# A change to a kernel

A Trainium2 kernel in Tile. Each change is traced through the code before it is run; then its result is given, and at the end why.

## The inputs

From the reference program:

~~~python
D_MODEL = 1024
BATCH = 1
SEQ = 128
DEPTH = 1
DEC_BATCH = 1
DEC_SEQ = 1024
PAST_LEN = 128
GRID_W = 64
HEAD_DIM = 64
D_A = D_MODEL
N_HEADS_A = D_A // HEAD_DIM
D_B = D_MODEL // 2
POOL_WINDOWS = (2, 4, 8, 16)
POOL_GROUPS = 4
POOL_GROUP_DIM = D_B // POOL_GROUPS
LORA_W = 64
LORA_A = 64
LORA_G = 128
D_FF = 2816
N_MOD = 9
SHIFT_W = 3 * D_A + 2 * LORA_W + 2 * LORA_A + LORA_G
MIX_IN = SHIFT_W + D_B + 2 * D_MODEL
ALPHA = (2 * DEPTH) ** 0.25
BETA = (8 * DEPTH) ** -0.25
LN_EPS = 1e-5
GN_EPS = 64e-5
kernel_name = 'hybrid_rwkv7_pool_diffusion_step'
_drawn_inputs = setup_inputs
def setup_inputs(seed: int = 0) -> dict:
    key = jax.random.key(seed)
    ks = jax.random.split(key, 32)
    f32 = jnp.float32
    nrm = lambda k, shape, scale: jax.random.normal(k, shape, f32) * scale
    return {
        'x_prompt': nrm(ks[0], (BATCH, SEQ, D_MODEL), 1.0),
        'x_sample': nrm(ks[1], (DEC_BATCH, DEC_SEQ, D_MODEL), 1.0),
        'c': nrm(ks[2], (DEC_BATCH, D_MODEL), 1.0),
        'state_rwkv': nrm(ks[3], (DEC_BATCH, DEPTH, 2, N_HEADS_A, HEAD_DIM, HEAD_DIM), 0.5),
        'c_ctx': nrm(ks[4], (D_MODEL,), 1.0),
        'w_mod': nrm(ks[5], (DEPTH, D_MODEL, N_MOD * D_MODEL), D_MODEL ** -0.5),
        'b_mod': nrm(ks[6], (DEPTH, N_MOD * D_MODEL), 0.01),
        'ln_g': 1.0 + nrm(ks[7], (DEPTH, 3, D_MODEL), 0.05),
        'ln_b': nrm(ks[8], (DEPTH, 3, D_MODEL), 0.02),
        'ffn_in': nrm(ks[9], (DEPTH, 2, D_MODEL, 2 * D_FF), D_MODEL ** -0.5),
        'ffn_out': nrm(ks[10], (DEPTH, 2, D_FF, D_MODEL), BETA * D_FF ** -0.5),
        'w_mix_in': nrm(ks[11], (DEPTH, D_MODEL, MIX_IN), D_MODEL ** -0.5),
        'mu_shift': jax.random.uniform(ks[12], (DEPTH, SHIFT_W), f32),
        'w0': nrm(ks[13], (DEPTH, 2, D_A), 0.5),
        'w_up': nrm(ks[14], (DEPTH, 2, LORA_W, D_A), LORA_W ** -0.5),
        'a0': nrm(ks[15], (DEPTH, 2, D_A), 0.5),
        'a_up': nrm(ks[16], (DEPTH, 2, LORA_A, D_A), LORA_A ** -0.5),
        'g_up': nrm(ks[17], (DEPTH, LORA_G, D_A), LORA_G ** -0.5),
        'k_k': 0.85 + nrm(ks[18], (DEPTH, D_A), 0.05),
        'k_a': 1.0 + nrm(ks[19], (DEPTH, D_A), 0.05),
        'r_k': nrm(ks[20], (DEPTH, N_HEADS_A, HEAD_DIM), 0.1),
        'lnx_g': 1.0 + nrm(ks[21], (DEPTH, D_A), 0.05),
        'lnx_b': nrm(ks[22], (DEPTH, D_A), 0.02),
        'w_o_rwkv': nrm(ks[23], (DEPTH, D_A, D_MODEL), BETA * D_A ** -0.5),
        'w_pool': nrm(ks[24], (DEPTH, POOL_GROUPS, POOL_GROUP_DIM, POOL_GROUP_DIM), POOL_GROUP_DIM ** -0.5),
        'pool_scale': 1.0 + nrm(ks[25], (DEPTH, D_B), 0.05),
        'w_o_pool': nrm(ks[26], (DEPTH, D_B, D_MODEL), BETA * D_B ** -0.5),
        'w_out': nrm(ks[27], (DEPTH, D_MODEL, D_MODEL), BETA * D_MODEL ** -0.5),
    }
def setup_inputs(seed=0):
    import zlib
    import numpy as np
    out = dict(_drawn_inputs(seed))
    spreads = {}
    factors = {'state_rwkv': 8.0, 'b_mod': 3.043, 'lnx_g': 25.742, 'lnx_b': 64.0, 'pool_scale': 8.0}
    for name, (base, spread) in spreads.items():
        noise = np.random.default_rng([zlib.crc32(name.encode()), seed]).standard_normal(out[name].shape)
        drawn = base * np.exp(spread * noise) if base else spread * noise
        out[name] = __import__('jax').numpy.asarray(drawn.astype(out[name].dtype))
    for name, factor in factors.items():
        out[name] = (out[name] * factor).astype(out[name].dtype)
    return out
~~~

## The kernel

This version passes the check below. Parts that the changes do not touch are left out, as marked.

~~~python
import math
from contextlib import ExitStack
import concourse.bass as bass
import concourse.tile as tile
from concourse import mybir
from concourse._compat import with_exitstack
F32 = mybir.dt.float32
F32R = mybir.dt.float32r
AF = mybir.ActivationFunctionType
ALU = mybir.AluOpType
AX = mybir.AxisListType
PSUM = bass.MemoryType.PSUM
DRAM = bass.MemoryType.DRAM
P = 128
TAIL = 4
MODS = 3
EARLY = 8
# ... lines 18 to 23 stand in the diff
KT = 8
# ... lines 25 to 30 stand in the diff
NFF = 22
H = 16
NP = 8
NSHIFT = 27
ALPHA = 2.0 ** 0.25
LN_EPS = 1e-5
GN_EPS = 64e-5
# ... lines 38 to 48 left out
def tile_step(ctx: ExitStack, tc: tile.TileContext, I: dict, O: dict):
    nc = tc.nc
    V, A, G, S, PE = nc.vector, nc.scalar, nc.gpsimd, nc.sync, nc.tensor
    cpool = ctx.enter_context(tc.tile_pool(name="cpool", bufs=1))
    dram = ctx.enter_context(tc.tile_pool(name="scr", bufs=1, space=DRAM))
# ... lines 54 to 57 left out
    ident, ones, bd = cst[:, 0, :], cst[:, 1, :], cst[:, 2, :]
    eps_ln = cpool.tile([P, 1], F32, name="eps_ln")
    G.memset(eps_ln, LN_EPS)
    half = cpool.tile([P, 8], F32, name="half")
    G.memset(half, -0.5)
    lna = cpool.tile([P, 2, 16], F32, name="lna")
    for i, nm in enumerate(("ln_g", "ln_b")):
# ... lines 65 to 68 left out
    V.tensor_scalar(hb0, par[:, PO["w0"]:PO["w0"] + 32], 0.5, None, ALU.mult)
    oka = cpool.tile([P, 8], F32, name="oka")
    V.tensor_scalar(oka, par[:, PO["k_a"]:PO["k_a"] + 8], -1.0, 1.0, ALU.mult, ALU.add)
    def pcol(name, i):
        return par[:, PO[name] + i:PO[name] + i + 1]
    def mcol(i, kt, seg):
        return mod[:, i * 8 + kt, seg:seg + 1]
    x1_d = [dram.tile([P, KT, BN], F32, name=f"x1_{b}") for b in range(NB)]
# ... lines 77 to 79 left out
    gab_d = [[dram.tile([P, 2, BN], F32, name=f"gab_{n}_{b}") for b in range(NB)] for n in range(8)]
    y_d = [[[dram.tile([P, 512], F32, name=f"y_{d}_{hb}_{t}") for t in range(9)] for hb in range(2)] for d in range(2)]
    yn_d = [[dram.tile([P, 4, BN], F32, name=f"yn_{hb}_{b}") for b in range(NB)] for hb in range(2)]
    qd_d = [[[dram.tile([2, 4, 6, 2, 32, 32], F32, name=f"qd_{d}_{hb}_{b}") for b in range(NB)] for hb in range(2)] for d in range(2)]
    nd_d = [[[dram.tile([32, 4, 6, 2, 32], F32, name=f"nd_{d}_{hb}_{b}") for b in range(NB)] for hb in range(2)] for d in range(2)]
    wi_d = [dram.tile([P, 16, 64], F32, name=f"wi_{u}") for u in range(18)]
    h2_d = [[dram.tile([P, KT, BN], F32, name=f"h2_{b}_{i}") for i in range(2)] for b in range(NB)]
    u_d = [dram.tile([P, T], F32, name=f"u_{g}") for g in range(4)]
    pin_d = [dram.tile([P, T], F32, name=f"pin_{g}") for g in range(4)]
# ... lines 89 to 95 stand in the diff
            look = self.look if look is None else look
            while len(self.got) < min(len(self.units), i + 1 + look):
# ... lines 98 to 106 stand in the diff
                self.got.append((h, l))
            return self.got[i]
    def mm3(ps, pairs, first=True, last=True):
        n = len(pairs)
        for k, (wh, wl, xh, xl) in enumerate(pairs):
            PE.matmul(ps, wh, xh, start=first and k == 0, stop=False)
            PE.matmul(ps, wh, xl, start=False, stop=False)
            PE.matmul(ps, wl, xh, start=False, stop=last and k == n - 1)
    def w3(w, kt):
        return w[:, kt * P:(kt + 1) * P]
    def split(t, hb, lb, kt, eng):
# ... lines 118 to 133 stand in the diff
            mp = self.psum.tile([P, 512], F32, name="lnm", tag="aux")
            PE.matmul(mp[:, :BN], ones, self.sum, start=True, stop=True)
            ms = self.t("lnms")
            A.copy(ms, mp[:, :BN])
            sq = [None, None]
            for kt in range(KT):
                if kt % 2:
                    G.tensor_tensor(acc[:, kt, :], acc[:, kt, :], ms, ALU.subtract)
                else:
                    V.tensor_tensor(acc[:, kt, :], acc[:, kt, :], mp[:, :BN], ALU.subtract)
                q = self.t("lnt")
                A.activation(q, acc[:, kt, :], AF.Square)
                if kt < 2:
                    sq[kt] = q
                else:
                    V.tensor_tensor(sq[kt % 2], sq[kt % 2], q, ALU.add)
            V.tensor_tensor(sq[0], sq[0], sq[1], ALU.add)
# ... lines 151 to 161 stand in the diff
                V.tensor_tensor(a, a, rs, ALU.mult)
                if hs is not None:
                    t = self.t("lnh")
                    for s0, s1, g in SEGS[b]:
                        A.activation(t[:, s0:s1], a[:, s0:s1], AF.Identity, bias=lnh[:, li, 1, kt, g:g + 1], scale=lnh[:, li, 0, kt, g:g + 1])
                    split(t, hs[0], hs[1], kt, V if kt % 4 == 3 else G)
                    if kt % 2:
                        V.tensor_scalar(a, a, lna[:, 0, li * 8 + kt:li * 8 + kt + 1], lna[:, 1, li * 8 + kt:li * 8 + kt + 1], ALU.mult, ALU.add)
                    else:
                        A.activation(a, a, AF.Identity, bias=lna[:, 1, li * 8 + kt:li * 8 + kt + 1], scale=lna[:, 0, li * 8 + kt:li * 8 + kt + 1])
                elif kt % 2:
                    V.tensor_scalar(a, a, pcol("ln_g", li * 8 + kt), pcol("ln_b", li * 8 + kt), ALU.mult, ALU.add)
                else:
# ... lines 175 to 186 stand in the diff
            for b in bs:
                gs[j, b] = t
        def gate(j, b, pg, pu):
            sg = tpl.tile([P, BN], F32, name="sg", tag="t", bufs=nt)
            A.activation(sg, pg[:, :BN], AF.Silu)
            lastv[0] = V.tensor_tensor(sg, sg, pu[:, :BN], ALU.mult)
            sl = slice(b * BN, (b + 1) * BN)
# ... lines 194 to 199 stand in the diff
                tick()
            gate(j, b, *pp)
        def out(js, ws, b, nm=None):
            sl = slice(b * BN, (b + 1) * BN)
            for n in range(8):
                po = psum.tile([P, 512], F32, name="po", tag="mm")
                mm3(po[:, :BN], [(w3(w[0], n), w3(w[1], n), gs[j, b][0][:, sl], gs[j, b][1][:, sl]) for j, w in zip(js, ws)])
                for s0, s1, g in SEGS[b]:
                    lastv[0] = V.scalar_tensor_tensor(accs[b][:, n, s0:s1], po[:, s0:s1], modh[:, gate_i // 4, n, g:g + 1],
# ... lines 209 to 214 stand in the diff
        else:
            ops = [("k", 0, None), ("g", 1, order_b)]
        nxt = 2
        for j in range(0, M, 2):
            if nxt < M:
                ops.append(("g", nxt, order_b))
                nxt += 1
            else:
                ops.append(("g", M, order_b[:1]))
# ... lines 224 to 238 left out
        for kind, j, _ in ops:
# ... lines 240 to 244 left out
        def emit(i):
# ... lines 246 to 259 left out
            if kind == "g":
                gtiles(j, order_b if j < M else bs)
                kept[j] = (a, c)
                for b in bs:
                    if hook is not None:
                        hook()
                    gu(j, a, c, b)
            elif kind == "o":
                for b in bs:
                    if hook is not None:
                        hook()
                    out((j, j + 1), (a, c), b)
# ... lines 272 to 279 stand in the diff
        with tc.manual_schedule(engines={PE.engine}):
            for i in range(nmain, len(ops)):
                emit(i)
# ... lines 283 to 296 stand in the diff
        m = mod[:, i * 8:i * 8 + 8, :]
        V.tensor_tensor(m, part[:, :, :, 0], part[:, :, :, 1], ALU.add)
        V.tensor_tensor(m, m, par[:, PO["b_mod"] + i * 8:PO["b_mod"] + i * 8 + 8].unsqueeze(2).broadcast_to([P, 8, 2]), ALU.add)
        if i in (4, 7):
            li = i // 3 - 1
            V.tensor_scalar(mod1, m, 1.0, None, ALU.add)
            bc = lambda nm: par[:, PO[nm] + li * 8:PO[nm] + li * 8 + 8].unsqueeze(2).broadcast_to([P, 8, 2])
            V.tensor_tensor(lnh[:, li, 0], mod1, bc("ln_g"), ALU.mult)
            V.tensor_tensor(lnh[:, li, 1], mod1, bc("ln_b"), ALU.mult)
            V.tensor_tensor(lnh[:, li, 1], lnh[:, li, 1], mod[:, i * 8 - 8:i * 8, :], ALU.add)
        if i in (2, 8):
            V.tensor_scalar(modh[:, i // 4], m, 0.5, None, ALU.mult)
        yield
    def pool(name, bufs=1, side="left", psum=False):
        kw = dict(space=PSUM) if psum else dict(side=side)
        return tc.tile_pool(name=name, bufs=bufs, reuse_waits="tile", **kw)
# ... lines 313 to 325 stand in the diff
            return w, pad, pad[:, 195:195 + 1040].rearrange("p (r c) -> p r c", c=65)
        def proj(self, it, b, hs):
            w, pad, grid = it
            ps = self.psum.tile([P, 512], F32, name="pm", tag="mm")
            gemm(ps, w, hs, b)
            if b == 0:
                A.copy(pad[:, 1:129], ps[:, 0:128])
                A.copy(grid[:, 0:4, 0:64], ps[:, 128:384].rearrange("p (r c) -> p r c", c=64))
# ... lines 334 to 346 stand in the diff
            G.tensor_tensor(sh[:, 0:128], sh[:, 0:128], pad[:, 1:129], ALU.subtract)
            G.tensor_tensor(s3, s3, grid[:, :, 0:64], ALU.subtract)
# ... lines 349 to 448 stand in the diff
            dn = {}
            for i, nm in enumerate(("w", "a")):
                dn[nm] = [mpool.tile([P, T], F32R, name=f"{nm}d{d}") for d in range(2)]
                for d in range(2):
                    S.dma_start(dn[nm][d].bitcast(F32), dn_d[2 * i + d])
            for p in range(NP):
                rkv = []
                for i in range(3):
                    t = rkv0.pop() if rkv0 else pl.tile([P, T], F32, name="rkv", tag="rkv", bufs=4)
# ... lines 458 to 466 stand in the diff
                V.tensor_copy(lwh, lw)
                V.tensor_tensor(lwl, lw, lwh.bitcast(F32), ALU.subtract)
                kkf = pl.tile([P, T], F32, name="kkf", tag="kkf", bufs=1)
                A.activation(kkf, rkv[1], AF.Copy, scale=pcol("k_k", p))
                sq = pl.tile([P, T], F32, name="sq", tag="sq", bufs=1)
                A.activation(sq, kkf, AF.Square)
                for b in range(NB):
                    sl = slice(b * BN, (b + 1) * BN)
                    ps = paux.tile([P, 512], F32, name="pn", tag="aux")
# ... lines 476 to 478 left out
                for b in range(NB):
# ... lines 480 to 493 left out
                    ps = paux.tile([P, 512], F32, name="pv", tag="aux")
# ... lines 495 to 500 left out
                    th = {}
# ... lines 502 to 504 left out
                            ps = paux.tile([P, 512], F32, name="pl", tag="aux")
# ... lines 506 to 512 left out
                    for d in range(2):
# ... lines 514 to 526 left out
                        end = cur[:, :, 63] if d == 0 else cur[:, :, 0]
# ... lines 528 to 542 left out
                    for e in range(2):
                        es = slice(e * 64, e * 64 + 64)
                        for cc in range(6):
                            for d, (ak, al, be) in enumerate(aks):
                                PE.matmul(pq[e][d * 64:d * 64 + 64, cc, :], ak[es, cc, be:be + 64], ak[es, cc, al:al + 64], start=True, stop=True)
                    Qs = pl.tile([P, 6, 2, 64], F32, name="Qs", tag="Qs", bufs=1)
                    for e in range(2):
                        A.copy(Qs[:, :, e, :], pq[e])
                    for d in range(2):
                        for hf in range(2):
                            p0 = d * 64 + hf * 32
                            S.dma_start(qd_d[d][p // 4][b][hf, p % 4].rearrange("c e s t -> s (c e) t"),
# ... lines 555 to 565 stand in the diff
        svctx = ExitStack()
        sv = svctx.enter_context(pool("sv"))
        def chunk0(u, d):
            j = u % 9
            if d == 0 or j == 0:
                return 2 * j
# ... lines 572 to 574 left out
        def solve(i, pps):
# ... lines 576 to 578 left out
            for k in range(2):
                u = 2 * i + k
                for d in range(2):
                    c0 = chunk0(u, d)
                    cb, cc, hb = c0 // 6, c0 % 6, u // 9
# ... lines 584 to 599 left out
            W = Wb[0]
# ... lines 601 to 610 left out
            for k in range(2):
                ks = slice(16 * k, 16 * k + 16)
                pm = pps.tile([P, 16, 32], F32, name="ph", tag=TAGP[0])
# ... lines 614 to 618 left out
                pm = pps.tile([P, 16, 32], F32, name="ph", tag=TAGP[0])
                for n in range(16 * k, 16 * k + 16):
                    PE.matmul(pm[0:32, n % 16, :], Mt[32:64, n, :], W[32:64, n, 32:64], start=True, stop=True)
                    PE.matmul(pm[96:128, n % 16, :], Mt[64:96, n, :], W[64:96, n, 0:32], start=True, stop=True)
                A.mul(W[0:32, ks, 32:64], pm[0:32], -1.0)
                A.mul(W[96:128, ks, 0:32], pm[96:128], -1.0)
                S.dma_start(wi_d[2 * i + k], W[:, ks])
        TAGP = ["aux"]
        with pool("m2") as pl:
            solve(0, paux)
# ... lines 629 to 635 stand in the diff
            for g, w in enumerate(WINDOWS):
                hw = w // 2
                base = (hw, TC + 3 * hw)
                invc = pl.tile([P, T], F32, name="invc", tag="invc", bufs=1)
                S.dma_start(invc, I["invc"][g].unsqueeze(0).broadcast_to([P, T]))
                pp = pl.tile([P, T + 32], F32, name="pp", tag="pp", bufs=2)
                G.memset(pp[:, 0:hw], 0.0)
                G.memset(pp[:, hw + TC:TC + 3 * hw], 0.0)
                G.memset(pp[:, T + 3 * hw:T + 4 * hw], 0.0)
                S.dma_start(pp[:, hw:hw + TC], pin_d[g][:, 0:TC])
                S.dma_start(pp[:, TC + 3 * hw:T + 3 * hw], pin_d[g][:, TC:])
                n, st, src = T + 4 * hw, 1, pp
                while st < w:
                    n -= st
                    dst = pl.tile([P, T + 32], F32, name="ws", tag="ws", bufs=3)
                    G.tensor_tensor(dst[:, :n], src[:, :n], src[:, st:st + n], ALU.add)
                    src = dst
                    st *= 2
                for o, ln, bs in ((0, TC, base[0]), (TC, T - TC, base[1])):
                    m = src[:, bs - hw:bs - hw + ln]
# ... lines 656 to 661 stand in the diff
    sgctx = ExitStack()
    gwpool = sgctx.enter_context(pool("gw", side="right"))
    sg = sgctx.enter_context(pool("sg", side="right"))
    gunits = []
    for b in range(NB):
        gunits += [(mix[31 + n], D) for n in range(EARLY, 8)]
        gunits.append((I["w_pool"].rearrange("p g c -> p (g c)"), 512))
        for n in range(8):
            gunits += [(mix[39 + n], D), (I["w_op"][n // 2][:, n % 2 * 512:n % 2 * 512 + 512], 512)]
    BO = (1, 0, 2)
    GW = Weights(gwpool, gunits, look=1, raw=2, hl=2, eng="p")
    def steps3(ps, trip, first=True, last=True):
        n = len(trip)
        for k, (wh, wl, xh, xl) in enumerate(trip):
# ... lines 676 to 681 left out
    def filler(psG):
        u = 0
        for b in range(NB):
# ... lines 685 to 688 left out
            def proj():
                ps = psG.tile([P, 512], F32, name="pm", tag="mm")
                w = GW.get(u)
                yield from steps3(ps[:, :BN], [(w3(w[0], i), w3(w[1], i), hh[0][:, i, :], hh[1][:, i, :]) for i in range(KT)])
                gt = sg.tile([P, BN], F32, name="gt", tag="gt", bufs=3)
                A.activation(gt, ps[:, :BN], AF.Sigmoid)
                return gt
# ... lines 696 to 721 left out
    with pool("s1") as pl, pool("spa", 2, psum=True) as psA, pool("spx", 2, psum=True) as psX, \
# ... lines 723 to 750 left out
        def slot(d, s):
            return s % 2 if d == 0 else 1 - s % 2
        def load(u):
            hb, q, cs = steps[2 * u]
            c = ctxs[u] = {"ak": {}, "LM": {}, "KBT": {}}
            for d in range(2):
                c0 = cs[d] // 2 * 2
                vh = slice(64, 128) if d == 0 else slice(0, 64)
                r0 = (c0 % 6) * 64
                S.dma_start(vus[d][u % 2][vh].rearrange("p k h v -> p k (h v)"),
                            vt_d[c0 // 6][r0:r0 + 128, 512 * hb:512 * hb + 512].rearrange("(k t) c -> t k c", k=2))
            c["W"] = pl.tile([P, 4, 2, 2, 64], F32, name="W", tag="W", bufs=2)
            S.dma_start(c["W"].rearrange("p a k e t -> p (a k e) t"), wi_d[u])
# ... lines 764 to 796 left out
        def main(s):
# ... lines 798 to 801 left out
            W = [c["W"][:, :, m[d]] for d in range(2)]
# ... lines 803 to 831 left out
            for d in range(2):
                Sc, Sb = states[q, d]
                sp = psM.tile([P, 4, 64], F32, name="sp", tag="m")
# ... lines 835 to 862 left out
        def group_norm(hb, tt):
# ... lines 864 to 882 left out
            vr = gn.tile([P, 8], F32, name="gvr", tag="gvr", bufs=2)
# ... lines 884 to 912 left out
        for _ in range(AHEAD):
# ... lines 914 to 934 left out
        for _ in fl:
# ... lines 936 to 938 left out
    with pool("e1", 9) as bpool, pool("et") as et, pool("ep", 6, psum=True) as psum, pool("ea", 2, psum=True) as paux:
        def blk(nm, dt=F32R):
            return bpool.tile([P, KT, BN], dt, name=nm, tag="blk")
        ys, ms, accs, hs = {}, {}, {}, {}
        gu = [0]
        pwctx = ExitStack()
        wpool = pwctx.enter_context(pool("pw", side="right"))
        pun = []
        W = Weights(wpool, pun, look=2, raw=2, hl=4, eng="pv")
        ectx = ExitStack()
        pl = ectx.enter_context(pool("e2"))
# ... lines 950 to 968 left out
                    ps = psum.tile([P, 512], F32, name="pm", tag="mm")
# ... lines 970 to 972 left out
        def w_o(b, at=None, mid=None):
            ms[b] = mh, ml = blk("mh"), blk("ml")
            for n in range(8):
# ... lines 976 to 979 left out
                ps = psum.tile([P, 512], F32, name="pm", tag="mm")
                gemm(ps, nextw(), ys, b)
                t = pl.tile([P, BN], F32, name="mt", tag="uf", bufs=2)
                V.tensor_tensor(t, gt[:, 0, :], ps[:, :BN], ALU.mult)
                G.tensor_tensor(t, t, gt[:, 1, :], ALU.add)
                split(t, mh, ml, n, G)
                tick()
        def w_out(b):
# ... lines 988 to 994 stand in the diff
                for s0, s1, g in SEGS[b]:
# ... lines 996 to 1003 stand in the diff
            pun += g_up + wo[:5] + g_up + wo[5:] + wo[:3] + g_up + wo[3:] + wt + wo + wt + wt
            yg(BO[0])
            w_o(BO[0], 5, BO[1])
            w_o(BO[1], 3, BO[2])
            w_out(BO[0])
            w_o(BO[2])
            w_out(BO[1])
            w_out(BO[2])
# ... lines 1012 to 1018 stand in the diff
        gctx.close()
def _constants(np):
    f = np.float32
    cst = np.zeros((P, 3, P), f)
    cst[:, 0] = np.eye(P, dtype=f)
    cst[:, 1] = 1.0 / D
# ... lines 1025 to 1047 left out
            inv[g, o:o + n] = (1.0 / cnt).astype(f)
    return {"cst": cst, "rmask": rm.reshape(P, 2, BN), "smask": sm, "invc": inv, "id32": idm}
def _layout(np, inputs):
    q = {k: np.asarray(v) for k, v in inputs.items()}
    c = np.ascontiguousarray
    a = {}
    x = np.concatenate([q["x_prompt"][0], q["x_sample"][0]], 0)
# ... lines 1055 to 1061 stand in the diff
    tiled = lambda w: c(w.reshape(w.shape[0] // P, P, w.shape[1] // P, P).transpose(2, 1, 0, 3).reshape(w.shape[1] // P, P, w.shape[0]))
    a["w_mix"] = tiled(q["w_mix_in"][0])
    a["w_o"] = tiled(q["w_o_rwkv"][0])
    a["w_out"] = tiled(q["w_out"][0])
    a["w_op"] = c(tiled(q["w_o_pool"][0]).reshape(4, 2, P, 512).transpose(0, 2, 1, 3).reshape(4, P, D))
    a["w_pool"] = c(q["w_pool"][0].transpose(1, 0, 2))
    up = np.stack([q["w_up"][0].reshape(P, D), q["a_up"][0].reshape(P, D)])
    up = up.reshape(2, 2, 64, NP, P).transpose(3, 2, 0, 1, 4).reshape(NP, 64, 4, P)
# ... lines 1070 to 1096 left out
~~~

## The check

Each version is built for the chip and then run in the instruction-level simulator with its race detector on. The run must end, and the outputs must be finite and agree with the reference within bounds. A version can fail by a data race, a semaphore race, a deadlock, NaN or inf, wrong values, a read of memory that it has not written, or a refusal by the build. The simulator fills memory that was never written with NaN and refuses most reads of bytes that still belong to an earlier tile. Tile gives a tile its slot at its first write; tiles of one tag take their slots in the order in which the code first writes them, while other ready work may be reordered; a deadlock over slots is found when the kernel is built.

## Change 1, to the kernel above

~~~diff
--- before.py
+++ after.py
@@ -18,6 +18,8 @@
 AHEAD = 60
 SPREAD = (7, 7, 12)
 GAP = 3
+GAPR = 2
+PER = 1
 TENG = "pv"
 EW = 128 + 1040
 D = 1024
@@ -25,6 +27,7 @@
 T = 1152
 TC = 128
 BN = 384
+PADW = 1300
 NB = 3
 CH = 64
 NCHUNK = T // CH
@@ -89,7 +92,8 @@
     dn_d = [dram.tile([P, T], F32, name=f"dn_{i}") for i in range(4)]
     gd_d = dram.tile([P, T], F32, name="gd_d")
     class Weights:
-        def __init__(self, pool, units, look=1, raw=2, hl=3, eng="pv"):
+        def __init__(self, pool, units, look=1, raw=2, hl=3, eng="pv", more=None):
+            self.more = more
             self.pool, self.units, self.look, self.raw, self.hl, self.eng = pool, units, look, raw, hl, eng
             self.got = []
         def get(self, i, look=None):
@@ -98,9 +102,10 @@
                 j = len(self.got)
                 src, w = self.units[j]
                 r = self.pool.tile([P, D], F32, name="wr", tag="wr", bufs=self.raw)
+                pl = self.more if self.more is not None and j % 4 > 1 else self.pool
                 S.dma_start(r[:, :w], src)
-                h = self.pool.tile([P, D], F32R, name="wh", tag="wh", bufs=self.hl)
-                l = self.pool.tile([P, D], F32R, name="wl", tag="wl", bufs=self.hl)
+                h = pl.tile([P, D], F32R, name="wh", tag="wh", bufs=self.hl)
+                l = pl.tile([P, D], F32R, name="wl", tag="wl", bufs=self.hl)
                 A.copy(h[:, :w], r[:, :w])
                 e = G if self.eng[j % len(self.eng)] == "p" else V
                 e.tensor_tensor(l[:, :w], r[:, :w], h[:, :w].bitcast(F32), ALU.subtract)
@@ -118,16 +123,24 @@
         A.copy(hb[:, kt, :], t)
         eng.tensor_tensor(lb[:, kt, :], t, hb[:, kt, :].bitcast(F32), ALU.subtract)
     class Norm:
-        def __init__(self, b, acc, li, pl, psum, nt, hs=None, dst=None):
-            self.b, self.acc, self.li, self.pl, self.psum, self.nt, self.hs, self.dst = b, acc, li, pl, psum, nt, hs, dst
+        def __init__(self, b, acc, li, pl, psum, nt, hs=None, dst=None, per=1):
+            self.b, self.acc, self.li, self.pl, self.psum, self.nt, self.hs, self.dst, self.per = b, acc, li, pl, psum, nt, hs, dst, per
         def t(self, nm):
             return self.pl.tile([P, BN], F32, name=nm, tag="t", bufs=self.nt)
         def add(self, n):
+            acc = self.acc
             if n == 1:
                 self.sum = self.t("lns")
-                G.tensor_tensor(self.sum, self.acc[:, 0, :], self.acc[:, 1, :], ALU.add)
-            elif n > 1:
-                G.tensor_tensor(self.sum, self.sum, self.acc[:, n, :], ALU.add)
+                G.tensor_tensor(self.sum, acc[:, 0, :], acc[:, 1, :], ALU.add)
+            elif n == 3:
+                self.odd = self.t("lns")
+                V.tensor_tensor(self.odd, acc[:, 2, :], acc[:, 3, :], ALU.add)
+            elif n in (4, 6):
+                G.tensor_tensor(self.sum, self.sum, acc[:, n, :], ALU.add)
+            elif n in (5, 7):
+                V.tensor_tensor(self.odd, self.odd, acc[:, n, :], ALU.add)
+            if n == 7:
+                V.tensor_tensor(self.sum, self.sum, self.odd, ALU.add)
         def run(self):
             b, acc, li = self.b, self.acc, self.li
             yield
@@ -151,11 +164,20 @@
             for _ in range(GAP):
                 yield
             vp = self.psum.tile([P, 512], F32, name="lnv", tag="aux")
-            PE.matmul(vp[:, :BN], ones, sq[0], start=True, stop=True)
-            sd = self.t("lnd")
-            A.activation(sd, vp[:, :BN], AF.Sqrt, bias=eps_ln)
+            for i in range(3):
+                PE.matmul(vp[:, i:i + 1], sq[0][:, i * P:(i + 1) * P], ones[:, 0:1], start=True, stop=True, skip_group_check=True)
+            vr = cpool.tile([P, 3], F32, name="lnvr", tag="lnvr", bufs=2)
+            V.tensor_scalar(vr, vp[:, 0:3], LN_EPS, None, ALU.add)
+            G.tensor_tensor(vr, vr, half[:, 0:3], ALU.pow)
+            dg = self.t("lnd")
+            V.scalar_tensor_tensor(dg.rearrange("p (i t) -> p i t", i=3), ident.unsqueeze(1).broadcast_to([P, 3, P]), float(D),
+                                   vr.unsqueeze(2).broadcast_to([P, 3, P]), ALU.mult, ALU.mult)
+            for _ in range(GAPR):
+                yield
+            rp = self.psum.tile([P, 512], F32, name="lnr", tag="aux")
+            PE.matmul(rp[:, :BN], ones, dg, start=True, stop=True)
             rs = self.t("lnr")
-            V.reciprocal(rs, sd)
+            A.copy(rs, rp[:, :BN])
             hs, dst = self.hs, self.dst
             for kt in range(KT):
                 a = acc[:, kt, :]
@@ -175,12 +197,20 @@
                     A.activation(a, a, AF.Identity, bias=pcol("ln_b", li * 8 + kt), scale=pcol("ln_g", li * 8 + kt))
                 if dst is not None:
                     S.dma_start(dst[:, kt, :], a)
+                if (kt + 1) % self.per == 0:
+                    yield
     pending, lastv = [], [None]
     def tick():
-        for g in list(pending):
-            if next(g, "end") == "end":
-                pending.remove(g)
-    def ffn(which, hs, accs, W, pl, tpl, psum, gate_i, norm, nt, hook=None, order_b=(0, 1, 2), lead=None):
+        for e in list(pending):
+            if next(e[1], "end") == "end":
+                pending.remove(e)
+    def need(b):
+        while any(e[0] == b for e in pending):
+            tick()
+    def start(nm):
+        pending.append((nm.b, nm.run()))
+        next(pending[-1][1])
+    def ffn(which, hs, accs, W, pl, tpl, psum, gate_i, norm, nt, hook=None, order_b=(0, 1, 2), lead=None, h1=None):
         gs = {}
         def gtiles(j, bs):
             t = [pl.tile([P, EW], F32R, name=nm, tag=nm, bufs=3) for nm in ("gh", "gl")]
@@ -194,6 +224,8 @@
             A.copy(gs[j, b][0][:, sl], sg)
             G.tensor_tensor(gs[j, b][1][:, sl], sg, gs[j, b][0][:, sl].bitcast(F32), ALU.subtract)
         def gu(j, a, c, b):
+            if hs is not h1:
+                need(b)
             pp = [psum.tile([P, 512], F32, name="pg", tag="mm") for _ in range(2)]
             for w, ps in zip((a, c), pp):
                 gemm(ps, w, hs, b)
@@ -209,6 +241,8 @@
                                            accs[b][:, n, s0:s1], ALU.mult, ALU.add)
                 if nm is not None:
                     nm.add(n)
+                if n % 4 == 3:
+                    tick()
         M = NFF - TAIL
         if lead is None:
             ops = [("g", 0, order_b[:2]), ("g", 1, order_b[:2]), ("G", 0, order_b[2:]), ("G", 1, order_b[2:])]
@@ -272,8 +306,7 @@
             else:
                 nm = norm(bs[0])
                 out((j, j + 1), (a, c), bs[0], nm)
-                pending.append(nm.run())
-                next(pending[-1])
+                start(nm)
         for i in range(nmain):
             emit(i)
         W.eng = TENG
@@ -283,14 +316,13 @@
             yield
     mod1 = cpool.tile([P, 8, 2], F32, name="mod1")
     modh = cpool.tile([P, 3, 8, 2], F32, name="modh")
-    def modulation(pl, silc, i):
-        part = pl.tile([P, 8, 2, 2], F32, name="mpart", tag="mpart", bufs=2)
+    def modulation(silc, wms, i):
+        part = cpool.tile([P, 8, 2, 2], F32, name="mpart", tag="mpart", bufs=2)
         for kt in range(8):
             for hf in range(2):
-                w = pl.tile([P, 512], F32, name="wm", tag="wm", bufs=2)
+                w, jk = wms[hf], wms[2]
                 S.dma_start(w, I["w_mod"][i * 8 + kt][:, hf * 512:hf * 512 + 512])
                 for s in range(2):
-                    jk = pl.tile([P, 512], F32, name="jk", tag="jk", bufs=1)
                     V.scalar_tensor_tensor(jk, w, 1.0, silc[:, s, hf * 512:hf * 512 + 512], ALU.mult, ALU.mult, accum_out=part[:, kt, s, hf:hf + 1])
                 if kt < 7 or hf == 0:
                     yield
@@ -313,13 +345,8 @@
     def gemm(ps, w, hs, b, nk=KT, off=0):
         mm3(ps[:, :BN], [(w3(w[0], off + k), w3(w[1], off + k), hs[b][0][:, k, :], hs[b][1][:, k, :]) for k in range(nk)])
     class Shift:
-        def __init__(self, pl, n, spl, psum):
-            self.spl, self.psum, self.n = spl, psum, 0
-            self.pads = []
-            for i in range(n):
-                t = pl.tile([P, 1300], F32, name=f"pad{i}")
-                G.memset(t, 0.0)
-                self.pads.append(t)
+        def __init__(self, pads, spl, psum):
+            self.pads, self.spl, self.psum, self.n = pads, spl, psum, 0
         def begin(self, w):
             pad = self.pads[self.n % len(self.pads)]
             self.n += 1
@@ -334,13 +361,16 @@
             else:
                 r0 = 4 + (b - 1) * 6
                 A.copy(grid[:, r0:r0 + 6, 0:64], ps[:, :BN].rearrange("p (r c) -> p r c", c=64))
-        def end(self, it, c, out, tag, bufs):
+        def load(self, it, tag, bufs):
             w, pad, grid = it
             sh = self.spl.tile([P, EW], F32R, name="sh", tag=tag, bufs=bufs).bitcast(F32)
             S.dma_start(sh[0::2, 0:128], pad[0::2, 0:128])
             S.dma_start(sh[1::2, 0:128], pad[1::2, 2:130])
             for j, o in enumerate((-1, 1, -65, 65)):
                 S.dma_start(sh[j::4, 128:], pad[j::4, 195 + o:195 + o + 1040])
+            return sh
+        def end(self, it, c, out, sh):
+            w, pad, grid = it
             mu = pcol("mu", c)
             s3 = sh[:, 128:].rearrange("p (r c) -> p r c", c=65)[:, :, 0:64]
             o3 = out[:, TC:].rearrange("p (r c) -> p r c", c=64)
@@ -349,100 +379,136 @@
             V.scalar_tensor_tensor(out[:, 0:TC], sh[:, 0:128], mu, pad[:, 1:129], ALU.mult, ALU.add)
             V.scalar_tensor_tensor(o3, s3, mu, grid[:, :, 0:64], ALU.mult, ALU.add)
     PCst = cpool.tile([P, 2, NCHUNK, NP], F32, name="PCst")
-    hctx = ExitStack()
+    hctx, slctx = ExitStack(), ExitStack()
     hpool = hctx.enter_context(pool("hpool", 6, "right"))
     def hblocks(nm):
         return [(hpool.tile([P, KT, BN], F32R, name=f"{nm}h{b}", tag="hb"), hpool.tile([P, KT, BN], F32R, name=f"{nm}l{b}", tag="hb"))
                 for b in range(NB)]
-    with pool("facc") as facc, pool("f1w", side="right") as wpool, pool("f1p", 6, psum=True) as psum, pool("f1a", 2, psum=True) as paux:
+    wpool = slctx.enter_context(pool("mw", side="right"))
+    slab = slctx.enter_context(pool("slab", side="right"))
+    with pool("facc") as facc, pool("f1w", side="right") as wmore, pool("f1p", 6, psum=True) as psum, pool("f1a", 2, psum=True) as paux:
         accs = [facc.tile([P, KT, BN], F32, name=f"acc{b}") for b in range(NB)]
         hs = hblocks("h1")
-        W = Weights(wpool, [(I["ffn_in"][0, 0, i], D) for i in range(2)], look=2, raw=2, hl=4, eng="pvv")
+        W = Weights(wpool, [(I["ffn_in"][0, 0, i], D) for i in range(2)], look=2, raw=2, hl=2, eng="vpv", more=wmore)
+        fm = slab.tile([P, 3 * PADW], F32, name="fm", tag="slab")
+        silc = fm[:, 0:2 * D].rearrange("p (s d) -> p s d", s=2)
+        wms = [fm[:, 2 * D + i * 512:2 * D + i * 512 + 512] for i in range(3)]
         with pool("st") as sp:
             cc = sp.tile([P, KT, 2], F32, name="cc")
             S.dma_start(cc, I["ccT"])
             A.activation(cc, cc, AF.Silu)
             m01 = sp.tile([P, 8, 2, 2], F32, name="m01")
             lead = [[psum.tile([P, 512], F32, name="pg", tag="mm") for _ in range(2)] for b in range(NB)]
-            for kt in range(KT):
-                w = sp.tile([P, 2, KT, P], F32, name="w01", tag="w01", bufs=3)
-                S.dma_start(w, I["w_mod01"][kt])
+            def mods01(kt):
+                w1 = sp.tile([P, KT, P], F32, name="w1", tag="w1", bufs=6)
+                S.dma_start(w1, I["w_mod1"][kt])
+                if kt == 0:
+                    W.get(0, 0)
+                    S.dma_start(silc, I["cc"].unsqueeze(0).broadcast_to([P, 2, D]))
+                    A.activation(silc, silc, AF.Silu)
+                w0 = sp.tile([P, D], F32, name="w0", tag="w1", bufs=6)
+                S.dma_start(w0, I["w_mod"][kt])
                 for b in range(NB):
                     S.dma_start(accs[b][:, kt, :], I["xT"][b][:, kt, :])
-                pm = paux.tile([P, 2, 2], F32, name="pmod", tag="aux")
-                for i in range(2):
-                    for k in range(KT):
-                        PE.matmul(pm[:, i, :], w[:, i, k, :], cc[:, k, :], start=(k == 0), stop=(k == KT - 1), skip_group_check=True)
-                for i in range(2):
-                    V.tensor_scalar(m01[:, kt, i, :], pm[:, i, :], pcol("b_mod", i * 8 + kt), float(i), ALU.add, ALU.add)
+                W.get(1, 0)
+                pm = paux.tile([P, 2], F32, name="pmod", tag="aux")
+                for k in range(KT):
+                    PE.matmul(pm, w1[:, k, :], cc[:, k, :], start=(k == 0), stop=(k == KT - 1), skip_group_check=True)
+                for s in range(2):
+                    jk = sp.tile([P, D], F32, name="jk", tag="jk", bufs=1)
+                    V.scalar_tensor_tensor(jk, w0, 1.0, silc[:, s, :], ALU.mult, ALU.mult, accum_out=m01[:, kt, 0, s:s + 1])
+                V.tensor_scalar(m01[:, kt, 1, :], pm, pcol("b_mod", 8 + kt), 1.0, ALU.add, ALU.add)
+                V.tensor_scalar(m01[:, kt, 0, :], m01[:, kt, 0, :], pcol("b_mod", kt), None, ALU.add)
                 for b in range(NB):
                     t = sp.tile([P, BN], F32, name="hf", tag="hf", bufs=4)
                     for s0, s1, g in SEGS[b]:
-                        V.tensor_scalar(t[:, s0:s1], accs[b][:, kt, s0:s1], m01[:, kt, 1, g:g + 1], m01[:, kt, 0, g:g + 1], ALU.mult, ALU.add)
-                    split(t, hs[b][0], hs[b][1], kt, V if b == 2 else G)
-                    V.tensor_scalar(accs[b][:, kt, :], accs[b][:, kt, :], ALPHA, None, ALU.mult)
-                    for w_, ps in zip((W.get(0, 0), W.get(1, 0)), lead[b]):
-                        mm3(ps[:, :BN], [(w3(w_[0], kt), w3(w_[1], kt), hs[b][0][:, kt, :], hs[b][1][:, kt, :])], kt == 0, kt == KT - 1)
+                        if b == 2:
+                            A.activation(t[:, s0:s1], accs[b][:, kt, s0:s1], AF.Identity, bias=m01[:, kt, 0, g:g + 1], scale=m01[:, kt, 1, g:g + 1])
+                        else:
+                            V.tensor_scalar(t[:, s0:s1], accs[b][:, kt, s0:s1], m01[:, kt, 1, g:g + 1], m01[:, kt, 0, g:g + 1], ALU.mult, ALU.add)
+                    split(t, hs[b][0], hs[b][1], kt, G)
+                    A.mul(accs[b][:, kt, :], accs[b][:, kt, :], ALPHA)
+            with tc.manual_schedule(engines={PE.engine, S.engine}):
+                for kt in range(KT + 1):
+                    if kt < KT:
+                        mods01(kt)
+                    if kt:
+                        k = kt - 1
+                        for b in range(NB):
+                            for w_, ps in zip((W.got[0], W.got[1]), lead[b]):
+                                mm3(ps[:, :BN], [(w3(w_[0], k), w3(w_[1], k), hs[b][0][:, k, :], hs[b][1][:, k, :])], k == 0, k == KT - 1)
         with pool("f1") as fp:
-            fctx = ExitStack()
-            fm = fctx.enter_context(pool("fm"))
-            silc = fm.tile([P, 2, D], F32, name="silc")
-            S.dma_start(silc, I["cc"].unsqueeze(0).broadcast_to([P, 2, D]))
-            A.activation(silc, silc, AF.Silu)
             hs2 = hblocks("h2")
             def mods():
                 for i in range(2, 9):
-                    yield from modulation(fm, silc, i)
-                fctx.close()
+                    yield from modulation(silc, wms, i)
             mg = mods()
             def hook():
                 with tc.issue_after(lastv[0].ins):
                     for _ in range(MODS):
                         next(mg, None)
             mix = I["w_mix"]
-            for _ in ffn(0, hs, accs, W, fp, fp, psum, 2, lambda b: Norm(b, accs[b], 0, fp, paux, 6, hs2[b], x1_d[b]), 6, hook, lead=lead):
+            for _ in ffn(0, hs, accs, W, fp, fp, psum, 2, lambda b: Norm(b, accs[b], 0, fp, paux, 6, hs2[b], x1_d[b], 4 if b == 2 else PER), 6, hook, lead=lead, h1=hs):
                 hs = hs2
-                with pool("pads") as pp:
-                    shift = Shift(pp, 3, fp, psum)
-                    d0 = len(W.units)
-                    W.units += [(mix[24 + i], D) for i in range(3)]
-                    its = [shift.begin(W.get(d0 + i)) for i in range(3)]
-                    for b in range(3):
-                        for it in its:
-                            shift.proj(it, b, hs)
-                            tick()
-                    for u, nm in enumerate(("w", "a", "g")):
-                        t = fp.tile([P, EW], F32R, name=f"d{nm}", tag="gh", bufs=3).bitcast(F32)
-                        t = t[:, 0:T]
-                        shift.end(its[u], 24 + u, t, "gl", 3)
-                        if nm == "w":
-                            A.activation(t, t, AF.Tanh)
-                        if nm == "g":
-                            A.activation(t, t, AF.Sigmoid)
-                            S.dma_start(gd_d, t)
-                        else:
-                            th = fp.tile([P, EW], F32R, name="th", tag="gh", bufs=3)[:, 0:T]
-                            tl = fp.tile([P, EW], F32R, name="tl", tag="gl", bufs=3)[:, 0:T]
-                            A.copy(th, t)
-                            G.tensor_tensor(tl, t, th.bitcast(F32), ALU.subtract)
-                            for d in range(2):
-                                r, q = slice(d * 64, d * 64 + 64), slice(64 - d * 64, 128 - d * 64)
-                                S.dma_start(dn_d[2 * u + d][r], th[r].bitcast(F32))
-                                S.dma_start(dn_d[2 * u + d][q], tl[r].bitcast(F32))
-            for b in range(NB):
-                for i in range(2):
-                    S.dma_start(h2_d[b][i], hs[b][i].bitcast(F32))
-    with pool("mw", side="right") as wpool, pool("mp", 4, psum=True) as psum, pool("ma", 2, psum=True) as paux, \
+                slot = slab.tile([P, 3 * PADW], F32, name="pads", tag="slab")
+                pads = [slot[:, i * PADW:(i + 1) * PADW] for i in range(3)]
+                for t in pads:
+                    G.memset(t, 0.0)
+                shift = Shift(pads, fp, psum)
+                d0 = len(W.units)
+                W.units += [(mix[24 + i], D) for i in (0, 1, 2, 3)]
+                its = {i: shift.begin(W.get(d0 + i)) for i in (2, 0, 1)}
+                def pin0(b):
+                    ps = psum.tile([P, 512], F32, name="pm", tag="mm")
+                    gemm(ps, W.get(d0 + 3), hs, b)
+                    tick()
+                    t = fp.tile([P, BN], F32, name="pin", tag="t", bufs=6)
+                    A.copy(t, ps[:, :BN])
+                    S.dma_start(pin_d[0][:, b * BN:(b + 1) * BN], t)
+                dsh = {}
+                for b in range(2):
+                    need(b)
+                    for i in range(3):
+                        shift.proj(its[i], b, hs)
+                        tick()
+                pin0(0)
+                pin0(1)
+                need(2)
+                for i in (2, 3, 0, 1):
+                    if i == 3:
+                        pin0(2)
+                    else:
+                        shift.proj(its[i], 2, hs)
+                        dsh[i] = shift.load(its[i], "gl", 3)
+                for u, nm in ((2, "g"), (0, "w"), (1, "a")):
+                    t = fp.tile([P, EW], F32R, name=f"d{nm}", tag="gh", bufs=3).bitcast(F32)
+                    t = t[:, 0:T]
+                    shift.end(its[u], 24 + u, t, dsh[u])
+                    if nm == "w":
+                        A.activation(t, t, AF.Tanh)
+                    if nm == "g":
+                        A.activation(t, t, AF.Sigmoid)
+                        S.dma_start(gd_d, t)
+                    else:
+                        th = fp.tile([P, EW], F32R, name="th", tag="gh", bufs=3)[:, 0:T]
+                        tl = fp.tile([P, EW], F32R, name="tl", tag="gl", bufs=3)[:, 0:T]
+                        A.copy(th, t)
+                        G.tensor_tensor(tl, t, th.bitcast(F32), ALU.subtract)
+                        for d in range(2):
+                            r, q = slice(d * 64, d * 64 + 64), slice(64 - d * 64, 128 - d * 64)
+                            S.dma_start(dn_d[2 * u + d][r], th[r].bitcast(F32))
+                            S.dma_start(dn_d[2 * u + d][q], tl[r].bitcast(F32))
+    with pool("mp", 4, psum=True) as psum, pool("ma", 2, psum=True) as paux, \
             pool("mq", 2, psum=True) as psQ:
         units = []
         for p in range(NP):
             units += [(mix[p], D), (mix[8 + p], D), (mix[16 + p], D)]
-        units += [(mix[j], D) for j in (27, 28, 29, 30)] + [(mix[31 + n], D) for n in range(EARLY)]
+        units += [(mix[j], D) for j in (28, 29, 30)] + [(mix[31 + n], D) for n in range(EARLY)]
         W = Weights(wpool, units, look=1, raw=2, hl=2)
         with pool("m1") as pl:
-            shift = Shift(pl, 2, pl, psum)
+            shift = Shift(pads[:2], pl, psum)
             rkv0 = [pl.tile([P, T], F32, name="rkv", tag="rkv", bufs=4)]
-            rmask = pl.tile([P, 2, BN], F32, name="rmask")
+            rmask = pads[2][:, 0:2 * BN].rearrange("p (d t) -> p d t", d=2)
             S.dma_start(rmask, I["rmask"])
             mctx = ExitStack()
             mpool = mctx.enter_context(pool("m0"))
@@ -458,9 +524,11 @@
                     it = shift.begin(W.get(3 * p + i))
                     for b in range(NB):
                         shift.proj(it, b, hs)
-                    shift.end(it, 8 * i + p, t, "sh", 2)
+                    shift.end(it, 8 * i + p, t, shift.load(it, "sh", 2))
                     rkv.append(t)
-                lw = pl.tile([P, 4, P], F32, name="lw", tag="lw", bufs=1)
+                if 1 <= p < 7:
+                    S.dma_start(h2_d[(p - 1) // 2][(p - 1) % 2], hs[(p - 1) // 2][(p - 1) % 2].bitcast(F32))
+                lw = pads[2][:, 2 * BN:2 * BN + 512].rearrange("p (i c) -> p i c", i=4)
                 S.dma_start(lw, I["wa_up"][p])
                 lwh = pl.tile([P, 4, P], F32R, name="lwh", tag="lwh", bufs=1)
                 lwl = pl.tile([P, 4, P], F32R, name="lwl", tag="lwl", bufs=1)
@@ -555,11 +623,11 @@
                                         Qs[p0:p0 + 32, :, :, 32 * hf:32 * hf + 32].rearrange("s c e t -> s (c e) t"))
                     S.dma_start(nd_d[0][p // 4][b][:, p % 4].rearrange("s c e t -> s (c e) t"), Qs[0:32, :, :, 32:64].rearrange("s c e t -> s (c e) t"))
                     S.dma_start(nd_d[1][p // 4][b][:, p % 4].rearrange("s c e t -> s (c e) t"), Qs[96:128, :, :, 0:32].rearrange("s c e t -> s (c e) t"))
-            for g in range(4):
+            for g in range(1, 4):
                 pin = pl.tile([P, EW], F32R, name="pin", tag="sh", bufs=2).bitcast(F32)
                 for b in range(NB):
                     ps = psum.tile([P, 512], F32, name="pm", tag="mm")
-                    gemm(ps, W.get(24 + g), hs, b)
+                    gemm(ps, W.get(23 + g), hs, b)
                     A.copy(pin[:, b * BN:(b + 1) * BN], ps[:, :BN])
                 S.dma_start(pin_d[g], pin[:, 0:T])
             mctx.close()
@@ -629,7 +697,7 @@
             for n in range(EARLY):
                 for b in range(NB):
                     ps = psum.tile([P, 512], F32, name="pm", tag="mm")
-                    gemm(ps, W.get(28 + n), hs, b)
+                    gemm(ps, W.get(27 + n), hs, b)
                     ga = pl.tile([P, BN], F32, name="ga", tag="ga", bufs=3)
                     A.activation(ga, ps[:, :BN], AF.Sigmoid)
                     S.dma_start(gab_d[n][b][:, 0, :], ga)
@@ -656,6 +724,7 @@
                     V.tensor_tensor(m, m, invc[:, o:o + ln], ALU.mult)
                     G.tensor_tensor(m, m, pp[:, bs:bs + ln], ALU.subtract)
                     S.dma_start(u_d[g][:, o:o + ln], m)
+    slctx.close()
     hctx.close()
     gctx = ExitStack()
     gn = gctx.enter_context(pool("gn", side="right"))
@@ -988,7 +1057,7 @@
             acc = accs[b] = blk("ac", F32)
             S.dma_start(acc, x1_d[b])
             hs[b] = (blk("h3h"), blk("h3l"))
-            nm = Norm(b, acc, 1, et, paux, 6, hs[b])
+            nm = Norm(b, acc, 1, et, paux, 6, hs[b], per=2)
             for n in range(8):
                 ps = psum.tile([P, 512], F32, name="pm", tag="mm")
                 gemm(ps, nextw(), ms, b)
@@ -996,8 +1065,7 @@
                     V.scalar_tensor_tensor(acc[:, n, s0:s1], ps[:, s0:s1], mcol(5, n, g), acc[:, n, s0:s1], ALU.mult, ALU.add)
                 nm.add(n)
                 tick()
-            pending.append(nm.run())
-            next(pending[-1])
+            start(nm)
         with tc.manual_schedule(engines={PE.engine}):
             g_up = [(I["g_up"], D)]
             wo, wt = [[(I[a][n], D) for n in range(8)] for a in ("w_o", "w_out")]
@@ -1012,7 +1080,7 @@
         ectx.close()
         W.eng = "pvv"
         with pool("f2") as fp:
-            for _ in ffn(1, hs, accs, W, fp, et, psum, 8, lambda b: Norm(b, accs[b], 2, et, paux, 6, None, O["yT"][b]), 6, order_b=BO):
+            for _ in ffn(1, hs, accs, W, fp, et, psum, 8, lambda b: Norm(b, accs[b], 2, et, paux, 6, None, O["yT"][b], 8 if b == 2 else 1), 6, order_b=BO):
                 while pending:
                     tick()
         pwctx.close()
@@ -1055,7 +1123,7 @@
     a["xT"] = c(x.reshape(NB, BN, KT, P).transpose(0, 3, 2, 1))
     a["cc"] = c(np.stack([q["c_ctx"], q["c"][0]]))
     a["ccT"] = c(a["cc"].reshape(2, KT, P).transpose(2, 1, 0))
-    a["w_mod01"] = c(q["w_mod"][0][:, :2 * D].reshape(KT, P, 2, KT, P).transpose(3, 1, 2, 0, 4))
+    a["w_mod1"] = c(q["w_mod"][0][:, D:2 * D].reshape(KT, P, KT, P).transpose(2, 1, 0, 3))
     a["w_mod"] = c(q["w_mod"][0].reshape(D, 72, P).transpose(1, 2, 0))
     a["ffn_in"] = c(q["ffn_in"][0].reshape(2, KT, P, 2, NFF, P).transpose(0, 4, 3, 2, 1, 5).reshape(2, NFF, 2, P, D))
     a["ffn_out"] = c(q["ffn_out"][0].reshape(2, NFF, P, D))
~~~

### Trace

1. The hunks, in order.
   - Constants `GAPR`, `PER` and `PADW` are added.
   - `Weights` takes a second pool, `more`, for units with `j % 4 > 1`.
   - `Norm` keeps two partial sums (tag "t"). It computes 1/std by column matmuls, a GpSimd pow and a diagonal matmul (tags "aux", "lnvr"), and it yields every `per` columns.
   - `pending` holds pairs, with new `need` and `start`. `out` ticks, and `gu` calls `need`.
   - `modulation` works in slices of a slab tile. `Shift` takes given pads and splits `end` into `load` and `end`.
   - The lead loop computes shift mods on VectorE and puts PE and SP under a manual schedule.
   - "mw" and "slab" open early on the right. Pin group 0 moves into `f1`.
   - `rmask` and `lw` move into `pads[2]`, the `h2_d` stores move into the p loop, and unit indices drop by one. The layout gets `w_mod1`.

2. `Weights`. Units 0,1 go to "mw", 2,3 to "f1w", 4,5 to "mw", each with `hl=2`. Unit j therefore waits for unit j-4, the same distance as a ring of 4. The decoder weights are four consecutive units, two in each pool. `its = {... for i in (2, 0, 1)}` calls `W.get(d0+2)` with look 2, whose limit `min(len, d0+5)` loads all four at once. The four displaced units were last used in tail code emitted before the yield. The later `Weights(wpool, ...)` uses tags of the same shape and no `more`, so the closed "f1w" is not touched.

3. `Norm.add`: n=1 gives acc0+acc1, n=3 gives odd=acc2+acc3, 4 and 6 go to sum, 5 and 7 to odd, and n=7 merges them. All eight columns are counted once.

4. Variance path. `vp[:, i:i+1]` is sq block^T times a 1/D column, so partition p of column i holds the variance of token 128i+p. Each `start=True` clears bits over the bank, but the Trainium skill says data is not cleared, and none of the three columns accumulates, so columns 0 and 1 survive. VectorE adds eps into SBUF `vr`. GpSimd's pow then reads only SBUF (`vr`, `half`), so it has no PSUM operand. `dg` is ident·1024·vr, and `ones`^T (1/1024) times dg gives vr[n] on every partition. `rs` is 1/std, as before. Shapes [P,3,128] and [P,384] agree.

5. Can tag "t" (6 slots) run out in code order? At yields a norm holds one tile: sum, then sq[0], then dg, then rs. Its peak is ms, sq0, sq1, q, which is 4, on the first tick after `start`. While C accumulates it holds sum and odd, which is 2. A 7 would need another norm's peak during that accumulation with a third norm also pending. In `w_out(BO[2])`, B's first tick comes after `add(0)`, where C holds nothing; A has had 8 ticks from `w_o` and 8 from `w_out(BO[1])`, more than the 10 it needs. In the ffn tail each `gu` ticks before the next `out`, so the peak falls there: 4 plus one rs each for older norms, at most 6. `sg`, `pin` and `lnh` are transient outside that peak. The mp, vp and rp tiles are each allocated and finished within one resume, so two "aux" slots suffice.

6. Is any block read before its norm is emitted, now that norms yield inside the column loop? `need(b)` stands before `proj` for b=0 and 1. `pin0(0)` and `pin0(1)` come after both, and `need(2)` precedes block 2. In the second ffn `h1=None`, so `if hs is not h1: need(b)` runs. In the first, the h1 blocks come from the lead loop and the test is false. `need` ends because each tick advances the finite generators.

7. Lead loop. `w1` and `w0` share tag "w1" with 6 slots, two per trip. Trip 3's `w1` waits for trip 0's pm matmuls, which stand on PE before `mm3` of k=0. Trip 3's `w0` waits at most for VectorE's products of trip 0, which need `silc`, loaded earlier on SP. PE order is pm(0), pm(1), mm3(0), ..., pm(7), mm3(6), mm3(7), and no edge points forward. `W.got[0]` and `W.got[1]` exist after `mods01(0)`. Banks: 6 lead plus 2 aux is 8.

8. Values there. `w_mod[kt]` is [P, D] with output channel on the partition; multiplied by `silc[:, s]` with `accum_out`, it gives the shift, and b_mod is added next. `w_mod1` after transpose(2,1,0,3) is [n][p,k,m], matching `w1[:, k, :]`; bias 8+kt and 1.0 are kept.

9. Slab. fm uses 0:2048 for silc and three 512 slices ending at 3584, within 3900. Tag "slab" has one slot: `pads` first writes after fm's last accessor, which comes from the hooks emitted before the yield. Nothing calls the hook later, so no wait closes a ring. Were pad borders lost? All three pads are memset; `proj` writes only 1:129 and grid columns 0:64, so `pads[0]` and `pads[1]` keep their zeros for `Shift(pads[:2])`. `pads[2]` is overwritten only by rmask (0:768) and lw (768:1280), after its loads, ordered as accesses of one tile.

10. Decoder tiles. `load` takes three "gl" slots, for 2, 0 and 1. `end` of g frees the first before `tl` of w needs it. "gh" runs t(g), t(w), th(w), and t(a) then takes t(g)'s slot after the `gd_d` store. `sh` columns 0:128 and 128:1168 are all written; the largest read end is 195+65+1040=1300. The order closes.

11. Indices: 24 rkv units, then mix 28..30 at 24..26 read by `W.get(23 + g)`, then the gates at `27 + n`. Mix 27 is `d0 + 3`, and `pin_d[0]` gets all three column ranges. `h2_d` for p=1..6 covers (0,0) to (2,1), before `hctx.close()`; no later line writes hs.

12. Space. In `f1`: hpool 73,728, mw 24,576, slab about 15,616, f1w 16,384, facc 36,864, f1 37,248, in all 204,416, against 204,448 before with pads. cpool gains about 320 bytes for mpart and lnvr. `st` totals about 202,200. In m2 the slab adds 15.6 KB beside "sv", whose tiles are left out, so that total cannot be formed. Right-side order is hpool, mw, slab, closed by `slctx.close()` and then `hctx.close()`.

13. Nothing followed to a failure. The riskiest new access is the late norm writing h2 blocks read by the projections and by the second ffn, closed by `need(b)`; next is the reused slab, closed by the single slot's release and the untouched zero borders. The remaining exposure is space in m2 and slot pressure in the unprinted tail order. The forecast is a pass.

Verdict before the run: it passes the check (chance of passing: 77 in 100).

### Result

The version passed the check.

## Why change 1 passed

A near version read memory that it had not written, or went out of bounds:

~~~text
RuntimeError: Attempt to read data for sbuf tensor h2h1_740 (id: 94) accessed memory that's potentially conflicting with
  - h1l1_252 (line 382, id: 24)
~~~

From that version to this one:

~~~diff
--- before.py
+++ after.py
@@ -18,6 +18,7 @@
 AHEAD = 60
 SPREAD = (7, 7, 12)
-GAP = 2
+GAP = 3
 GAPR = 2
+PER = 1
 TENG = "pv"
 EW = 128 + 1040
@@ -241,4 +242,6 @@
                 if nm is not None:
                     nm.add(n)
+                if n % 4 == 3:
+                    tick()
         M = NFF - TAIL
         if lead is None:
@@ -446,5 +449,5 @@
                         next(mg, None)
             mix = I["w_mix"]
-            for _ in ffn(0, hs, accs, W, fp, fp, psum, 2, lambda b: Norm(b, accs[b], 0, fp, paux, 6, hs2[b], x1_d[b], 4 if b == 2 else 1), 6, hook, lead=lead, h1=hs):
+            for _ in ffn(0, hs, accs, W, fp, fp, psum, 2, lambda b: Norm(b, accs[b], 0, fp, paux, 6, hs2[b], x1_d[b], 4 if b == 2 else PER), 6, hook, lead=lead, h1=hs):
                 hs = hs2
                 slot = slab.tile([P, 3 * PADW], F32, name="pads", tag="slab")
@@ -465,4 +468,5 @@
                 dsh = {}
                 for b in range(2):
+                    need(b)
                     for i in range(3):
                         shift.proj(its[i], b, hs)
~~~

The place where the change could most easily break is block order after the first FFN. `Norm.run`, already a generator before the change, now also yields inside its column loop, so the `split` calls that write a block's h2 tiles may not yet be emitted when the yielded body begins its projections. `shift.proj(its[i], b, hs)` reads all eight columns of that block through `gemm`.

The near version lacked `need(b)` in `for b in range(2)`. Its message says a read of `h2h1_740` touched memory potentially conflicting with `h1l1_252`. Both come from `hpool`, which has six slots of tag "hb", so the h2 blocks reuse the h1 bytes. The read of block 1's high half came before its writes, and the bytes still counted as the old h1 tile's. The message names no reading instruction; apart from `split`, which reads the column just written, the first `proj` with b=1 is the tile's first reader in the printed code, so if any later read lacks a write, this one does too. The diff's other lines change only how many ticks a norm needs or gets (`GAP`, the tick in `out`) or nothing (`PER` is 1, as before).

In this version `need(b)` ticks until no pending entry has that block number, so any `split` calls that remain are emitted before the block's first `gemm`; for block 1 the ticks added in `out`, with those of the b=0 projections, have already emitted all eight columns, so there `need(b)` is a guard. `need(2)` guards block 2 in the same way, and `pin0(0)` and `pin0(1)` follow both earlier calls.

The rule, that a version can fail by a read of memory that it has not written and that the simulator refuses most reads of bytes still belonging to an earlier tile, comes from the check's stated terms and the message. The effect on a chip is not run.

The trace in hindsight. One detail of step 13 is false: the second ffn reads the h3 blocks that `w_out` sets up, not the h2 blocks; `need(b)` in `gu` guards those. Step 6 decided it, and step 13 named the same access and `need(b)`, the line the near version lacked.

Recounted: the `f1` sum is 73,728 + 24,576 + 15,616 + 16,384 + 36,864 + 37,248 = 204,416; a norm with `per=2` needs 3 + 2 + 4 yields and one closing call, 10; the largest pad read ends at 1300; units 24 to 26 match `W.get(23 + g)`.

Steps 2, 5 and 9 lean on the left-out tail order and hook calls, and step 12 left the m2 total open. The pass settles space and slot pressure for the build and the simulator.

To carry over. When a producer advanced by ticks gains yields between its writes, check that every consumer of its tiles first drains that block's entry, above all where the new tiles reuse an older tile's slots.
